# A change to a kernel

A Trainium2 kernel in Tile. Each change is traced through the code before it is run; then its result is given, and at the end why.

## The inputs

From the reference program:

~~~python
D_MODEL = 1024
BATCH = 1
SEQ = 256
DEPTH = 1
HEAD_DIM = 64
ROPE_THETA = 10000.0
EPS = 1e-6
NEG_INF = -1e30
DIL_GROUPS = ((128, 1), (512, 4), (2048, 16))
N_DIL_GROUPS = 3
DIL_HEADS_PER_GROUP = 4
DIL_HEADS = N_DIL_GROUPS * DIL_HEADS_PER_GROUP
DIL_WIDTH = DIL_HEADS * HEAD_DIM
DIL_OUT = DIL_HEADS_PER_GROUP * HEAD_DIM
DIFF_HEADS = D_MODEL // (2 * HEAD_DIM)
DIFF_QK_WIDTH = DIFF_HEADS * 2 * HEAD_DIM
DIFF_V_WIDTH = DIFF_HEADS * 2 * HEAD_DIM
DIFF_Q_BLOCK = 128
N_BRANCHES = 2
GATE_WIDTH = N_BRANCHES * D_MODEL
IN_WIDTH = 3 * DIL_WIDTH + 2 * DIFF_QK_WIDTH + DIFF_V_WIDTH + GATE_WIDTH
IN_SPLITS = (DIL_WIDTH, 2 * DIL_WIDTH, 3 * DIL_WIDTH,
             3 * DIL_WIDTH + DIFF_QK_WIDTH,
             3 * DIL_WIDTH + 2 * DIFF_QK_WIDTH,
             3 * DIL_WIDTH + 2 * DIFF_QK_WIDTH + DIFF_V_WIDTH)
PEER_HEADS = 8
PEER_N_KEYS = 128
PEER_N_EXPERTS = PEER_N_KEYS * PEER_N_KEYS
PEER_TOPK = 16
PEER_QUERY_DIM = 256
PEER_CHUNK = 128
CHUNK = 64
def setup_inputs(seed=0):
    out = dict(first_inputs(seed))
    for name, value in second_inputs(seed + 1).items():
        if name != "x":
            out[name + "_2"] = value
    return out
def setup_inputs(seed=0):
    import zlib
    import numpy as np
    out = dict(_drawn_inputs(seed))
    spreads = {}
    factors = {'norm1_g': 4.375,
     'b_gate': 6.56,
     'qn_a': 7.009,
     'kn_a': 8.0,
     'qn_b': 7.135,
     'kn_b': 8.0,
     'lam_q1': 2.89,
     'lam_q2': 8.0,
     'lam_k2': 4.349,
     'subln_g': 4.967,
     'norm2_g': 2.798,
     'hgrn_norm_2': 3.943,
     'xattn_norm_2': 7.337,
     'mem_norm_2': 3.67,
     'b_group_2': 23.988,
     'b_expert_2': 45.721,
     'final_norm_2': 8.021,
     'ffn_norm_2': 7.932}
    for name, (base, spread) in spreads.items():
        noise = np.random.default_rng([zlib.crc32(name.encode()), seed]).standard_normal(out[name].shape)
        drawn = base * np.exp(spread * noise) if base else spread * noise
        out[name] = __import__('jax').numpy.asarray(drawn.astype(out[name].dtype))
    for name, factor in factors.items():
        out[name] = (out[name] * factor).astype(out[name].dtype)
    return out
~~~

## The kernel

This version passes the check below. Parts that the changes do not touch are left out, as marked.

~~~python
import math
from contextlib import ExitStack
import numpy as np
import concourse.bass as bass
import concourse.tile as tile
from concourse import mybir
F32 = mybir.dt.float32
F32R = mybir.dt.float32r
I32 = mybir.dt.int32
U32 = mybir.dt.uint32
AF = mybir.ActivationFunctionType
OP = mybir.AluOpType
AX = mybir.AxisListType
ET = mybir.EngineType
PSUM = bass.MemoryType.PSUM
# ... lines 16 to 22 stand in the diff
ROWS_A = 8
ROWS_B = 6
_COLS = [("c", 8), ("b_ada", 48), ("norm1_g", 8), ("norm2_g", 8), ("subln_g", 1),
         ("mix_norm", 8), ("xattn_norm", 8), ("mem_norm", 8), ("ffn_norm", 8),
         ("hgrn_norm", 4), ("conv_w", 12), ("hgrn_lb", 8), ("lam", 4)]
COL = {}
NCOL = 0
for _n, _w in _COLS:
    COL[_n] = (NCOL, _w)
    NCOL += _w
_ROWS_A = [("qn_a", 64), ("kn_a", 64), ("qn_b", 64), ("kn_b", 64), ("inv_freq", 32)]
ROWA = {}
NROWA = 0
for _n, _w in _ROWS_A:
# ... lines 37 to 50 left out
def pack(a):
# ... lines 52 to 54 left out
    r["x"] = np.ascontiguousarray(x.reshape(2, 128, D))
    lam = np.zeros((4, 128), np.float32)
    for i, n in enumerate(("lam_q1", "lam_k1", "lam_q2", "lam_k2")):
        lam[i, :64] = a[n][0]
    src = {"c": a["c"][0], "b_ada": a["b_ada"][0], "norm1_g": a["norm1_g"][0], "norm2_g": a["norm2_g"][0],
           "subln_g": a["subln_g"][0], "mix_norm": a["mix_norm_2"][0], "xattn_norm": a["xattn_norm_2"][0],
           "mem_norm": a["mem_norm_2"][0], "ffn_norm": a["ffn_norm_2"][0], "hgrn_norm": a["hgrn_norm_2"][0],
           "conv_w": a["conv_w_2"][0], "hgrn_lb": a["hgrn_lb_2"], "lam": lam}
    r["cols"] = np.concatenate([_cols(src[n]) for n, _ in _COLS], axis=1)
# ... lines 64 to 66 left out
    r["rowsa"] = np.concatenate([_rows(srcr[n]) for n, _ in _ROWS_A], axis=1)
    r["b_gate"] = _rows(a["b_gate"][0])
    r["pos"] = np.ascontiguousarray(a["positions"][0].reshape(2, 128).T)
    r["ident"] = np.eye(128, dtype=np.float32)
# ... lines 71 to 95 left out
    cb, cc, cx, hq, hf, hi, hg = [w[:, i * 512:(i + 1) * 512] for i in range(7)]
# ... lines 97 to 108 left out
    wr = np.concatenate([a["w_group_2"][0], a["w_expert_2"][0]], axis=1)
# ... lines 110 to 120 left out
def build(tc, I, out):
    nc = tc.nc
    V, S, G, PE, SY = nc.vector, nc.scalar, nc.gpsimd, nc.tensor, nc.sync
    es = ExitStack()
    def pool(name, bufs=1, space=None, side=None):
        kw = {}
        if space is not None:
            kw["space"] = space
        if side is not None:
            kw["side"] = side
        return tc.tile_pool(name=name, bufs=bufs, **kw)
    with es:
        const = es.enter_context(pool("const"))
        st = {"behind": (), "ahead": [], "loads": 0}
        def stream(stack, raw, hi, lo, na=None):
            if na:
                st["acc"] = stack.enter_context(pool("acc", na, PSUM))
                st["aux"] = stack.enter_context(pool("aux", 8 - na, PSUM))
            if raw:
                st["raw"] = stack.enter_context(pool("raw", raw))
            if hi:
                st["hi"] = stack.enter_context(pool("hi", hi))
                st["lo"] = stack.enter_context(pool("lo", lo))
        smp = es.enter_context(pool("small", 4))
        dramp = es.enter_context(pool("dram", 1, bass.MemoryType.DRAM))
        def load(src, ring="raw"):
            raw = st[ring].tile([128, 1024], F32, name="raw", tag="raw")
            ins = SY.dma_start(raw, src)
            st["loads"] += 1
            if st["ahead"] and st["loads"] % 4 == 0:
                with tc.issue_after(ins.ins):
                    SY.dma_start(*st["ahead"].pop(0))
            return raw
        def behind():
# ... lines 155 to 172 left out
        def acc():
            return st["acc"].tile([128, 512], F32, name="acc", tag="acc")
        def aux():
            return st["aux"].tile([128, 512], F32, name="aux", tag="aux")
        def small(w, name, dt=F32, bufs=None):
            return smp.tile([128, w], dt, name=name, tag=name, bufs=bufs)
        def split_chunk(x):
            h = st["hi"].tile([128, D], F32R, name="xnh", tag="hi")
            l = st["lo"].tile([128, D], F32R, name="xnl", tag="lo")
            with behind():
                S.copy(h, x)
                return (h, l), V.tensor_sub(l, x, h.bitcast(F32))
        def tok_gen(aT, src, ks, n, use, tail=False):
            j = 1024 // n
            pss = [acc()[:, 0:n] for _ in range(2)]
            def jobs(u, w, c):
                sl = slice(c * 128, (c + 1) * 128)
# ... lines 190 to 206 left out
        def tok_block(aT, src, ks, n=512, tail=False):
            got = []
            for _ in tok_gen(aT, src, ks, n, got.extend, tail):
                pass
            return got
# ... lines 212 to 224 left out
        def split_evac(hl, k0, n, ps, A=None, B=None, tmp=None):
# ... lines 226 to 228 left out
            for i in range(n):
# ... lines 230 to 235 left out
                else:
                    b = B[:, k0 + i:k0 + i + 1]
                    S.activation(hi, p, AF.Identity, bias=b, scale=a)
                    h32 = tmp.tile([128, T], F32, name="h32", tag="h32")
                    V.tensor_scalar(h32, p, a, b, op0=OP.mult, op1=OP.add)
                    V.tensor_sub(lo, h32, hi.bitcast(F32))
        def turn(pss, x, c):
            for q, ps in enumerate(pss):
                for i in range(2):
                    k = 2 * q + i
                    PE.transpose(ps[:, i * T + c * 128:i * T + (c + 1) * 128], x[:, k * 128:(k + 1) * 128], ident)
        def to_T(hl, xs, nk, A=None, B=None, tmp=None):
            for k in range(0, nk, 2):
                ps = aux()
                for c in range(2):
                    turn([ps], xs[c][:, k * 128:], c)
                split_evac(hl, k, 2, ps, A, B, tmp)
        def rstd_of(ssq, w, n):
            ms = small(w, "ms")
            V.tensor_scalar(ms, ssq, 1.0 / n, EPS, op0=OP.mult, op1=OP.add)
            r = small(w, "rstd")
            G.tensor_tensor(r, ms, neghalf[:, 0:w], op=OP.pow)
            return r
        def norm_chunk(x, xn, gain=None):
            sq = small(2, "ssq2")
            for h in range(2):
                hs = slice(h * 512, (h + 1) * 512)
                last = S.activation(xn[:, hs], x[:, hs], AF.Square, accum_out=sq[:, h:h + 1])
            ssq = small(1, "ssq")
            V.tensor_add(ssq, sq[:, 0:1], sq[:, 1:2])
            r = rstd_of(ssq, 1, D)
            if gain is None:
                return last, V.tensor_scalar(xn, x, r, None, op0=OP.mult)
            return last, V.scalar_tensor_tensor(xn, x, r, gain, op0=OP.mult, op1=OP.mult)
        def norm(xs, tmp, name):
            xn = [tmp.tile([128, D], F32, name=f"{name}{c}") for c in range(2)]
            for c in range(2):
                norm_chunk(xs[c], xn[c])
            return xn
        class Turned:
            def __init__(self, xn):
                self.pss, self.xn = None, xn
            def chunk(self, x, c, gain=None):
                st["behind"] = norm_chunk(x, self.xn[c], gain)
                if self.pss is None:
                    self.pss = [aux() for _ in range(4)]
                turn(self.pss, self.xn[c], c)
            def evac(self, hl, A, B, tmp):
                for q, ps in enumerate(self.pss):
                    split_evac(hl, 2 * q, 2, ps, A, B, tmp)
        def hl_tiles(p, nk, name):
# ... lines 287 to 293 stand in the diff
            o, ww = COL[n]
            return cols[:, o + i:o + (ww if w is None else i + w)]
        ident = const.tile([128, 128], F32, name="ident")
        iota = const.tile([128, 128], F32, name="iota")
        before = const.tile([128, 128], F32, name="before")
        neghalf = const.tile([128, 16], F32, name="neghalf")
        V.memset(neghalf, -0.5)
        ones = const.tile([128, 128], F32, name="ones")
        V.memset(ones, 1.0)
        xs = [const.tile([128, D], F32, name=f"x{c}") for c in range(2)]
        csil = const.tile([128, 8], F32, name="csil")
        S.activation(csil, col("c"), AF.Silu)
        mods = const.tile([128, 48], F32, name="mods")
        def ada(v, tmp, row=None, ring="raw"):
            a = tmp.tile([128, D], F32, name="ada", tag="ada", bufs=1)
            for k in range(8):
                raw = load(I["w_ada"][v, k], ring)
                if k == 0:
                    V.tensor_scalar(a, raw, csil[:, 0:1], None, op0=OP.mult)
                else:
                    V.scalar_tensor_tensor(a, raw, csil[:, k:k + 1], a, op0=OP.mult, op1=OP.add)
                yield
            if row is not None:
                for h in range(2):
                    sl = slice(h * 512, (h + 1) * 512)
                    ps = (acc if v < 5 else aux)()
                    PE.matmul(ps, ones, a[:, sl], start=True, stop=True)
                    V.tensor_add(row[:, sl], ps, row[:, sl])
                return
            ps = (acc if v < 5 else aux)()
            for k in range(8):
                PE.matmul(ps[:, k:k + 1], a[:, k * 128:(k + 1) * 128], ones[:, 0:1], start=True, stop=True)
            V.tensor_add(mods[:, v * 8:(v + 1) * 8], ps[:, 0:8], col("b_ada", v * 8, 8))
        def gain_shift(v_sc, gname, name):
            a = const.tile([128, 8], F32, name=name)
            V.tensor_scalar(a, mods[:, v_sc * 8:(v_sc + 1) * 8], 1.0, None, op0=OP.add)
            V.tensor_mul(a, a, col(gname))
# ... lines 331 to 335 left out
        with ExitStack() as ph:
            stream(es, 0, 0, 0, 4)
            stream(ph, 4, 3, 3)
            b1 = ph.enter_context(pool("b1"))
            g1row = b1.tile([128, D], F32, name="g1row")
            oaT = hl_tiles(b1, 2, "oaT")
            obT = hl_tiles(b1, 8, "obT")
# ... lines 343 to 345 left out
            hT = hl_tiles(hTp, 8, "hT")
            with pool("xnp") as xnp, pool("xnt", 2) as t0, pool("rawa", 4) as xnp_a:
# ... lines 348 to 371 left out
                for j in range(16):
                    key(j) if j < 8 else next(vs, 0)
                    if j == 7:
                        xn = norm(xs, xnp, "xm")
# ... lines 376 to 381 left out
            with ExitStack() as ph3:
                b0 = ph3.enter_context(pool("b0"))
                tp = ph3.enter_context(pool("b0t", 2))
# ... lines 385 to 432 left out
                def turn_qk(nb, c, t1):
                    pt = aux()
# ... lines 435 to 439 left out
                def qk(nb, pss):
                    last = None
                    for c in range(2):
                        ps = pss[c].rearrange("p (h e) -> p h e", h=8)
                        sq = tp.tile([128, 8, 64], F32, name="sq", tag="ta")
                        ssq = small(8, "ssq8")
# ... lines 446 to 460 left out
                        last = t1
# ... lines 462 to 508 left out
                def dil_b(j, c, sm, rz):
                    pT = tp.tile([128, 6, 128], F32, name="pT", tag="pT")
                    for q in range(2):
                        pt = aux()
# ... lines 513 to 518 left out
                    po = aux()
# ... lines 520 to 530 left out
                pl = aux()
                PE.matmul(pl[:, 0:2], ones, lamc, start=True, stop=True)
                el = const.tile([128, 2], F32, name="el")
# ... lines 534 to 541 left out
                def diff_a(hp, c):
# ... lines 543 to 553 left out
                    for b, s in ((0, s1), (1, s2)):
                        V.tensor_reduce(nm[:, 2 * b:2 * b + 2], s.rearrange("p (a b) -> p a b", a=2),
                                        axis=AX.X, op=OP.max, negate=True)
                        p[b] = tp.tile([128, 512], F32, name="pd", tag=("ta", "tb")[b])
                        for i in range(2):
                            S.activation(p[b][:, i * 256:(i + 1) * 256], s[:, i * 256:(i + 1) * 256], AF.Exp,
                                         bias=nm[:, 2 * b + i:2 * b + i + 1],
                                         accum_out=z[:, 2 * b + i:2 * b + i + 1])
# ... lines 562 to 566 left out
                    for i in range(2):
                        sl = slice(i * 256, (i + 1) * 256)
# ... lines 569 to 571 left out
                def diff_b(hp, c, a, rz):
                    pt = aux()
                    for i in range(4):
                        PE.transpose(pt[:, i * 128:(i + 1) * 128], a[:, i * 128:(i + 1) * 128], ident)
                    aT = tp.tile([128, 512], F32, name="aT", tag="pT")
                    S.copy(aT, pt)
                    po = aux()
# ... lines 579 to 584 left out
                    sq = tp.tile([128, 256], F32, name="osq", tag="tc")
                    ssq = small(2, "ssqo")
                    for i in range(2):
                        sl = slice(i * 128, (i + 1) * 128)
                        S.activation(sq[:, sl], po[:, sl], AF.Square, scale=rz[:, i:i + 1],
                                     accum_out=ssq[:, i:i + 1])
# ... lines 591 to 593 left out
                    for i in range(2):
                        sl = slice(i * 128, (i + 1) * 128)
# ... lines 596 to 604 left out
                def attention():
                    last = None
                    for kind in (0, 1):
                        for i in range(4):
                            for c in range(2):
# ... lines 610 to 612 left out
                                last = (kind, i, c, *st_)
                                yield
                    diff_b(*last[1:])
                def gate_cols():
                    for nb in range(4):
                        def use(pss, nb=nb):
                            ns = slice(nb * 512, (nb + 1) * 512)
                            for c in (1, 0):
                                sl = gates[c][:, ns]
# ... lines 622 to 638 left out
            tp = ph.enter_context(pool("mixt", 2))
            mixed = [mxp.tile([128, D], F32, name=f"mixed{c}") for c in range(2)]
            for nb in range(2):
                sl = slice(nb * 512, (nb + 1) * 512)
# ... lines 643 to 652 left out
            h2 = [pe_.enter_context(pool(f"h2{c}", side="right")).tile([128, D], F32, name=f"h2{c}") for c in range(2)]
            A2 = gain_shift(4, "norm2_g", "A2")
            def row(cs, new=acc):
                pss = [new() for _ in range(2)]
                for j in range(8):
                    PE.matmul(pss[j // 4][:, j % 4 * 128:(j % 4 + 1) * 128], cs[:, j:j + 1].to_broadcast([128, 128]),
                              ident, start=True, stop=True)
# ... lines 660 to 663 left out
            sq = [small(2, f"ssqh2{c}", bufs=1) for c in range(2)]
            def add_res(c, po, nb):
                sl = slice(nb * 512, (nb + 1) * 512)
# ... lines 667 to 673 left out
            po = tok_block(mT, I["w_out"][1], 8, tail=True)
# ... lines 675 to 677 left out
            for c in range(2):
# ... lines 679 to 681 left out
                ssq = small(1, "ssq")
                V.tensor_add(ssq, sq[c][:, 0:1], sq[c][:, 1:2])
                V.tensor_scalar(h2[c], xs[c], rstd_of(ssq, 1, D), None, op0=OP.mult)
        with pe_ as ph:
# ... lines 686 to 716 left out
            def evac_h2(c, pss):
                cs = slice(c * 128, (c + 1) * 128)
# ... lines 719 to 724 left out
            def query(h, c0, n):
                cs, w = slice(c0 * 128, (c0 + n) * 128), n * 128
# ... lines 727 to 868 left out
            tt = Turned(part)
# ... lines 870 to 872 left out
            def close(c):
                sq = small(2, "ssqcl")
                for i in range(2):
                    hs = slice(i * 512, (i + 1) * 512)
                    V.tensor_mul(part[c][:, hs], vacc[c, i], g2row[:, hs])
                    V.tensor_add(xs[c][:, hs], xs[c][:, hs], part[c][:, hs])
                    S.activation(part[c][:, hs], xs[c][:, hs], AF.Square, accum_out=sq[:, i:i + 1])
                ssq = small(1, "ssq")
                V.tensor_add(ssq, sq[:, 0:1], sq[:, 1:2])
                V.tensor_scalar(part[c], xs[c], rstd_of(ssq, 1, D), None, op0=OP.mult)
            def choices():
                for g in groups[1:]:
                    n = 0
                    for _ in select(*g):
                        n += 1
                        yield
                    for _ in range(16 - n):
# ... lines 890 to 896 left out
            for n in range(0, len(todo), 2):
# ... lines 898 to 903 left out
                if pend is not None:
# ... lines 905 to 907 left out
                    for _ in range(3 if i in (4, 7, 10, 13) else 2):
# ... lines 909 to 911 left out
                    if i == 20:
                        g2r = row(mods[:, 40:48], aux)
                    if i == 22:
                        row_copy(g2row, g2r)
                    if pend[0:3] == (7, 0, 14):
                        before_close(0)
                        close(0)
                    if pend[0:3] == (6, 1, 14):
                        before_close(1)
                pend = (h, c, k, 2, a)
            weights(*pend)
            for i in range(2):
                sums(7, 1, 14 + i)
            close(1)
            tt.pss = [aux() for _ in range(4)]
# ... lines 927 to 933 stand in the diff
            SY.dma_start(kT, kdram.rearrange("j p t -> p j t"))
            SY.dma_start(vx, vdram.rearrange("c p d -> p c d"))
            mx_ = ph.enter_context(ExitStack())
            stream(mx_, 6, 0, 0)
            mp = mx_.enter_context(pool("mix2"))
            yT = hl_tiles(mp, 8, "yT")
            hT = hl_tiles(mp, 8, "hT2")
            tp = mx_.enter_context(pool("mixt2", 2))
            tt.evac(hT, col("mix_norm"), None, tp)
            hg = mx_.enter_context(ExitStack())
            gp = hg.enter_context(pool("hgrn"))
            lev = gp.tile([128, 8, 128], I32, name="lev")
            SY.dma_start(lev, I["levels"])
            lbc = col("hgrn_lb")
            mxl = small(4, "mxl")
            V.tensor_max(mxl, lbc[:, 0:4], lbc[:, 4:8])
            e01 = small(8, "e01")
# ... lines 951 to 958 left out
            V.tensor_scalar(omlb, lb, -1.0, 1.0, op0=OP.mult, op1=OP.add)
# ... lines 960 to 963 left out
            for h in range(4):
                ps = stat_tile(I["w_zq"][h], hT)
                S.activation(P[:, h], ps, AF.Sigmoid)
                V.tensor_scalar(P[:, h], P[:, h], omlb[:, h:h + 1], lb[:, h:h + 1], op0=OP.mult, op1=OP.add)
                S.activation(k4[:, h], ps, AF.Sigmoid, scale=-1.0)
                V.tensor_scalar(k4[:, h], k4[:, h], omlb[:, h:h + 1], None, op0=OP.mult)
            S.activation(P.rearrange("p a b -> p (a b)"), P.rearrange("p a b -> p (a b)"), AF.Ln)
            G.memset(R, 0.0)
            for h in range(4):
                ps = stat_tile(I["w_zq"][4 + h], hT)
                S.copy(q4[:, h], ps)
            vt = gp.tile([128, 2, 512], F32, name="vt2")
            pss = tok_block(hT, I["w_vg"][0], 8)
            for c in range(2):
                S.copy(vt[:, c], pss[c])
            ST = gp.tile([128, 4, 2, 128], F32, name="ST")
            G.memset(ST, 0.0)
            SX = gp.tile([128, 4, 128], F32, name="SX")
            for li, B in enumerate((0, 1, 2, 4, 8, 16, 32, 64, 128)):
# ... lines 983 to 1008 left out
                for hh in range(2):
                    ps = aux()
# ... lines 1011 to 1014 left out
                    V.copy_predicated(ST[:, hh * 2:hh * 2 + 2].rearrange("p a b t -> p (a b) t"),
                                      lev[:, li, None, :].to_broadcast([128, 4, 128]),
                                      ps.rearrange("p (a t) -> p a t", a=4))
            pss = tok_block(hT, I["w_vg"][1], 8)
            for c in range(2):
                sg = tp.tile([128, 512], F32, name="sg", tag="sg")
                S.activation(sg, pss[c], AF.Silu)
                po = aux()
                for h in range(4):
                    hs = slice(h * 128, (h + 1) * 128)
                    if c == 1:
                        PE.matmul(po[:, hs], SX[:, h], vt[:, 0, hs], start=True, stop=False)
                    PE.matmul(po[:, hs], ST[:, h, c], vt[:, c, hs], start=c == 0, stop=True)
                o = tp.tile([128, 4, 128], F32, name="oh", tag="oh")
                ssq = small(4, "ssqh")
                S.activation(o.rearrange("p a b -> p (a b)"), po, AF.Square)
                V.tensor_reduce(ssq, o, axis=AX.X, op=OP.add)
                r = rstd_of(ssq, 4, 128)
                V.tensor_mul(o.rearrange("p a b -> p (a b)"), po, sg)
                V.tensor_mul(o, o, r.unsqueeze(2).to_broadcast([128, 4, 128]))
                if c == 0:
                    oh0 = o
            for h in range(0, 4, 2):
                ps = aux()
                for i in range(2):
                    for c, oc in ((0, oh0), (1, o)):
                        PE.transpose(ps[:, i * T + c * 128:i * T + (c + 1) * 128], oc[:, h + i], ident)
                split_evac((yT[0][:, 4:8], yT[1][:, 4:8]), h, 2, ps, col("hgrn_norm"), None, tp)
            for ct in range(4):
                cc = stat_tile(I["w_conv"][ct], hT)
                ccs = tp.tile([128, T], F32, name="ccs", tag="ccs")
                S.copy(ccs, cc)
                cx = stat_tile(I["w_conv"][4 + ct], hT)
                u = tp.tile([128, T + 2], F32, name="uc", tag="uc")
                G.memset(u[:, 0:2], 0.0)
                V.tensor_mul(u[:, 2:], cx, ccs)
                cv = tp.tile([128, T], F32, name="cv", tag="cv")
                V.tensor_scalar(cv, u[:, 0:T], col("conv_w", ct, 1), None, op0=OP.mult)
                for j in (1, 2):
                    V.scalar_tensor_tensor(cv, u[:, j:j + T], col("conv_w", 4 * j + ct, 1), cv,
                                           op0=OP.mult, op1=OP.add)
                cb = stat_tile(I["w_conv"][8 + ct], hT)
                V.tensor_mul(cv, cb, cv)
# ... lines 1058 to 1064 stand in the diff
                    pss = tok_block(aT, src[nb], 8, tail=nb == 1)
# ... lines 1066 to 1080 stand in the diff
            oT = hl_tiles(qp, 8, "oT")
            sc = 1.0 / 16.0
            for h in range(4):
                for i in range(2):
                    ps = stat_tile(I["w_q"][2 * h + i], hq)
                    S.copy(qT[:, 2 * h + i], ps)
                pT = tp.tile([128, 2, T], F32, name="pTx", tag="pTx")
                pb = aux()
                for c in range(2):
                    s = aux()
                    for i in range(2):
                        PE.matmul(s[:, 0:T], qT[:, 2 * h + i, c * 128:(c + 1) * 128], kT[:, 2 * h + i],
                                  start=i == 0, stop=i == 1)
                    nm = small(1, "nmx")
                    V.tensor_reduce(nm, s[:, 0:T], axis=AX.X, op=OP.max, negate=True)
                    V.tensor_scalar(nm, nm, sc, None, op0=OP.mult)
                    p = tp.tile([128, T], F32, name="px", tag="px")
                    z = small(1, "zx")
                    S.activation(p, s[:, 0:T], AF.Exp, bias=nm, scale=sc, accum_out=z)
                    V.reciprocal(z, z)
                    V.tensor_scalar(p, p, z, None, op0=OP.mult)
                    for m in range(2):
                        PE.transpose(pb[:, m * T + c * 128:m * T + (c + 1) * 128], p[:, m * 128:(m + 1) * 128], ident)
                S.copy(pT.rearrange("p a b -> p (a b)"), pb)
                po = aux()
                for i in range(2):
                    for m in range(2):
# ... lines 1108 to 1149 stand in the diff
            rk = rank[:, None, :].to_broadcast([128, 2, 4])
            def bc4(m):
                return m.unsqueeze(2).to_broadcast([128, 2, 4])
            def first_max(p, name):
                m = small(2, name + "v")
                V.tensor_reduce(m, p, axis=AX.X, op=OP.max)
                oh = mp.tile([128, 2, 4], F32, name=name)
                V.tensor_tensor(oh, p, bc4(m), op=OP.is_equal)
                V.tensor_mul(oh, oh, rk)
                r = small(2, name + "r")
                V.tensor_reduce(r, oh, axis=AX.X, op=OP.max)
                V.tensor_tensor(oh, rk, bc4(r), op=OP.is_equal)
                return oh, m
            def exps(x, m, name):
                p = mp.tile([128, 2, 4], F32, name=name)
                V.tensor_sub(p, x, bc4(m))
# ... lines 1166 to 1173 stand in the diff
                             oh[:, c, None, :].to_broadcast([128, 4, 4]))
# ... lines 1175 to 1215 stand in the diff
            cxf = cx.rearrange("p c g e -> p c (g e)")
            def back(pairs):
                for j in pairs:
                    ps = aux()
                    for c in range(2):
                        PE.transpose(ps[:, c * 128:(c + 1) * 128], Pm[:, c, j * 128:(j + 1) * 128].bitcast(F32),
                                     ident)
                    (S.copy if j % 2 == 0 else V.tensor_copy)(PT[:, j], ps[:, 0:T])
            def place_weights(j0):
                ps = aux()
                for j in range(4):
                    for c in range(2):
                        PE.matmul(ps[:, 2 * j:2 * j + 2], Pm[:, c, (j0 + j) * 128:(j0 + j + 1) * 128].bitcast(F32),
                                  cxf[:, c, 2 * (j0 + j):2 * (j0 + j) + 2], start=c == 0, stop=c == 1)
                for i in range(2):
                    p = slice(i * 64, (i + 1) * 64)
                    V.tensor_copy(cw[p, j0:j0 + 4], ps[p, 0:8].rearrange("p (j i) -> p i j", i=2)[:, i])
            def wide(src):
                raw = st["raw"].tile([128, 2048], F32, name="raw", tag="raw")
                SY.dma_start(raw, src)
                return raw
            def up_gate(j, between):
                hid = tp.tile([128, 512], F32, name="hid", tag="hid")
                sgt = tp.tile([128, 512], F32, name="sgt", tag="sgt", bufs=1)
                for which in range(2):
                    ps = aux()
                    for u in range(4):
                        w = wide(I["w_gu"][j, which, u])
                        for i in range(2):
                            k = 2 * u + i
                            for e in range(2):
                                PE.matmul(ps[e * 64:(e + 1) * 64], XT[:, k, (2 * j + e) * 64:(2 * j + e + 1) * 64],
                                          w[:, (2 * e + i) * 512:(2 * e + i + 1) * 512], start=k == 0, stop=k == 7)
                        if which == 0 and u == 1:
# ... lines 1250 to 1252 left out
                    else:
                        V.scalar_tensor_tensor(hid, ps, cw[:, j:j + 1], sgt, op0=OP.mult, op1=OP.mult)
                return hid
            def turn(hid):
                ps = aux()
                for f in range(4):
                    PE.transpose(ps[:, f * 128:(f + 1) * 128], hid[:, f * 128:(f + 1) * 128], ident)
                hT = tp.tile([128, 512], F32, name="hTm", tag="hTm")
                S.copy(hT, ps)
                return hT
            def down(j, hT):
                Y = [aux() for _ in range(2)]
                for f in range(4):
                    w = wide(I["w_dn"][j, f])
                    for h in range(2):
                        for e in range(2):
                            PE.matmul(Y[h][e * 64:(e + 1) * 64], hT[:, f * 128 + e * 64:f * 128 + (e + 1) * 64],
                                      w[:, e * 1024 + h * 512:e * 1024 + (h + 1) * 512], start=f == 0, stop=f == 3)
                ys = []
                for h in range(2):
                    yh = tp.tile([128, 512], F32R, name=f"yh{h}", tag=f"yh{h}", bufs=1)
                    yl = tp.tile([128, 512], F32R, name=f"yl{h}", tag=f"yl{h}", bufs=1)
                    split(yh, yl, Y[h])
                    ys.append((yh, yl))
                return ys
            def to_tokens(j, ys, out_):
                for h in range(2):
                    for c in range(2):
                        for p in range(2):
                            PE.matmul(out_[c, h], PT[:, j, c * 128:(c + 1) * 128], ys[h][p], start=j == 0 and p == 0,
                                      stop=j == 7 and p == 1)
            def experts(late):
# ... lines 1285 to 1290 stand in the diff
                        to_tokens(j - 2, box.pop("y"), out_)
                for j in range(9):
                    if j < 8:
                        box[j] = up_gate(j, lambda j=j: between(j))
# ... lines 1295 to 1301 stand in the diff
                for c in range(2):
# ... lines 1303 to 1341 stand in the diff
            o = [tp.tile([128, D], F32, name="of", tag="of") for c in range(2)]
            ssq = [small(1, f"ssqf{c}") for c in range(2)]
            S.activation(o[0], xs[0], AF.Square, accum_out=ssq[0])
            V.tensor_tensor_reduce(o[1], xs[1], xs[1], scale=1.0, scalar=0.0, op0=OP.mult, op1=OP.add,
                                   accum_out=ssq[1])
            for c in range(2):
                r = rstd_of(ssq[c], 1, D)
                for h in range(2):
                    hs = slice(h * 512, (h + 1) * 512)
                    V.scalar_tensor_tensor(o[c][:, hs], xs[c][:, hs], r, final[:, hs], op0=OP.mult, op1=OP.mult)
                    (SY if h == 0 else S).dma_start(out[0, c * 128:(c + 1) * 128, hs], o[c][:, hs])
def kernel(**inputs):
    import concourse.bacc as _bacc
    from concourse.bass_utils import run_bass_kernel_spmd as _run
# ... lines 1356 to 1359 left out
    o = nc.dram_tensor("out_0_dram", (1, T, D), mybir.dt.from_np(np.dtype("float32")), kind="ExternalOutput").ap()
# ... lines 1361 to 1364 left out
~~~

## The check

Each version is built for the chip and then run in the instruction-level simulator with its race detector on. The run must end, and the outputs must be finite and agree with the reference within bounds. A version can fail by a data race, a semaphore race, a deadlock, NaN or inf, wrong values, a read of memory that it has not written, or a refusal by the build. The simulator fills memory that was never written with NaN and refuses most reads of bytes that still belong to an earlier tile. Tile gives a tile its slot at its first write; tiles of one tag take their slots in the order in which the code first writes them, while other ready work may be reordered; a deadlock over slots is found when the kernel is built. The race detector takes semaphore waits and drains, with what follows from them, as order. Queue order serves between TensorE's matmuls and transposes, except in the row-tile case below; on another engine it does not order a compute instruction's write after an earlier compute instruction's read, whatever the distance. It also counts as data races, when nothing orders them, two engines on one PSUM bank and 32-partition quadrant, reads included; two matmuls from different row tiles of one tiling mode into one bank and quadrant; and two Pool instructions in which different Q7 cores both read or both write the same 16 partitions, the cores being counted from each operand's start partition. A wait on an engine's compute instruction covers its earlier compute instructions. Most reads of SBUF or PSUM bytes last written under another tensor's name are refused, padding included.

## Change 1, to the kernel above

~~~diff
--- before.py
+++ after.py
@@ -16,7 +16,7 @@
 EPS = 1e-6
 T = 256
 D = 1024
-MOE_RAW = 10
+MOE_RAW = 11
 GL_STEP = 1
 ADA_STEP = 2
 A_N = 14
@@ -287,7 +287,6 @@
             return tuple(p.tile([128, nk, T], F32R, name=name + x, tag=name + x) for x in "hl")
         cols = const.tile([128, NCOL], F32, name="cols")
         SY.dma_start(cols, I["cols"])
-        xd = dramp.tile([2, 128, D], F32, name="xd")
         kdram = dramp.tile([8, 128, T], F32, name="kdram")
         vdram = dramp.tile([2, 128, D], F32, name="vdram")
         def col(n, i=0, w=None):
@@ -927,7 +926,7 @@
             for c in range(2):
                 turn(tt.pss, part[c], c)
         with ExitStack() as ph:
-            stream(es, 0, 3, 3)
+            stream(ph, 0, 3, 3)
             kvp = ph.enter_context(pool("kv"))
             kT = kvp.tile([128, 8, T], F32, name="kT")
             vx = kvp.tile([128, 2, D], F32, name="vx")
@@ -1058,7 +1057,7 @@
                 S.copy(yT[0][:, ct], cv)
                 V.tensor_sub(yT[1][:, ct], cv, yT[0][:, ct].bitcast(F32))
             hg.close()
-            def add_out(aT, src, gain=None, then=None):
+            def add_out(aT, src):
                 tt = Turned(pair("l"))
                 for nb in range(2):
                     sl = slice(nb * 512, (nb + 1) * 512)
@@ -1066,15 +1065,14 @@
                     for c in range(2):
                         V.tensor_add(xs[c][:, sl], pss[c], xs[c][:, sl])
                         if nb == 1:
-                            tt.chunk(xs[c], c, gain)
-                            if then is not None:
-                                then(tt, c)
+                            tt.chunk(xs[c], c)
                 return tt
             tt = add_out(yT, I["w_out2"])
             mx_.close()
             qp = ph.enter_context(pool("xat"))
             tp = ph.enter_context(pool("xatt", 2))
-            hq = hl_tiles(qp, 8, "hq")
+            hqp = es.enter_context(pool("hqp", side="right"))
+            hq = hl_tiles(hqp, 8, "hq")
             tt.evac(hq, col("xattn_norm"), None, tp)
             st["raw"] = es.enter_context(pool("rawm", MOE_RAW, side="right"))
             qT = qp.tile([128, 8, T], F32, name="qT", tag="qT")
@@ -1108,42 +1106,62 @@
                         PE.matmul(po[:, i * T:(i + 1) * T], vx[:, m, (2 * h + i) * 128:(2 * h + i + 1) * 128],
                                   pT[:, m], start=m == 0, stop=m == 1)
                 split_evac(oT, 2 * h, 2, po, None, None, tp)
-            ffn = tp.tile([128, D], F32, name="ffn", tag="ffn", bufs=1)
-            SY.dma_start(ffn, I["ffn"])
-            wr = qp.tile([128, 160], F32, name="wr")
+            wr = qp.tile([128, 8, 20], F32, name="wr")
             br = qp.tile([128, 20], F32, name="br")
-            SY.dma_start(wr, I["w_route"])
+            SY.dma_start(wr, I["w_route"].rearrange("p (k n) -> p k n", k=8))
             SY.dma_start(br, I["b_route"])
+            gcol = col("ffn_norm")
+            V.tensor_mul(wr, wr, gcol.unsqueeze(2).to_broadcast([128, 8, 20]))
             lg = small(40, "lg", bufs=1).rearrange("p (a b) -> p a b", a=2)
-            hT = qp.tile([128, 8, T], F32, name="hT3", tag="qT")
-            def logits(tt, c):
+            xT = qp.tile([128, 8, T], F32, name="xT3", tag="qT")
+            sq = [small(2, f"ssqr{c}", bufs=1) for c in range(2)]
+            xhl = [[t.rearrange("p k t -> p (k t)")[:, c * D:(c + 1) * D] for t in hq] for c in range(2)]
+            pls = {}
+            def add_half(c, nb, po):
+                sl = slice(nb * 512, (nb + 1) * 512)
+                V.tensor_add(xs[c][:, sl], po, xs[c][:, sl])
+                pt = aux()
+                for i in range(4):
+                    k = 4 * nb + i
+                    PE.transpose(pt[:, i * 128:(i + 1) * 128], xs[c][:, k * 128:(k + 1) * 128], ident)
+                sj = tp.tile([128, 512], F32, name="sj", tag="sj")
+                S.activation(sj, xs[c][:, sl], AF.Square, accum_out=sq[c][:, nb:nb + 1])
                 cs = slice(c * 128, (c + 1) * 128)
-                if c == 1:
-                    xhl.append(split_chunk(tt.xn[0])[0])
-                for q, ps in enumerate(tt.pss):
-                    last = S.copy(hT[:, 2 * q:2 * q + 2, cs], ps.rearrange("p (a t) -> p a t", a=2)[:, :, cs])
-                pl = acc()
-                for k in range(8):
-                    PE.matmul(pl[:, 0:20], hT[:, k, cs], wr[:, k * 20:(k + 1) * 20], start=k == 0, stop=k == 7)
-                if c == 0:
-                    V.tensor_add(lg[:, c], pl[:, 0:20], br)
-                    return
-                st["behind"] = (last, st["behind"][1])
-                hl, last = split_chunk(tt.xn[1])
-                xhl.append(hl)
-                with tc.issue_after(last.ins):
-                    V.tensor_add(lg[:, c], pl[:, 0:20], br)
-            xhl = []
-            tt = add_out(oT, I["w_o"], ffn, logits)
+                (V.tensor_copy if nb == 1 else S.copy)(xT[:, 4 * nb:4 * nb + 4, cs],
+                                                       pt.rearrange("p (a t) -> p a t", a=4))
+            def logits(c, nb):
+                if nb == 0:
+                    pls[c] = aux()[:, 0:20]
+                cs = slice(c * 128, (c + 1) * 128)
+                for k in range(4 * nb, 4 * nb + 4):
+                    PE.matmul(pls[c], xT[:, k, cs], wr[:, k], start=k == 0, stop=k == 7)
+            def scaled(c):
+                ssq = small(1, "ssq")
+                V.tensor_add(ssq, sq[c][:, 0:1], sq[c][:, 1:2])
+                r = rstd_of(ssq, 1, D)
+                V.scalar_tensor_tensor(lg[:, c], pls[c], r, br, op0=OP.mult, op1=OP.add)
+                S.activation(xhl[c][0], xs[c], AF.Copy, scale=r)
+                return r
+            for c, po in enumerate(tok_block(oT, I["w_o"][0], 8)):
+                add_half(c, 0, po)
+            po = tok_block(oT, I["w_o"][1], 8, tail=True)
+            for c in range(2):
+                logits(c, 0)
+            rs = []
+            for c in range(2):
+                add_half(c, 1, po[c])
+                logits(c, 1)
+                rs.append(scaled(c))
+            def lows(c):
+                return V.scalar_tensor_tensor(xhl[c][1], xs[c], rs[c], xhl[c][0].bitcast(F32), op0=OP.mult,
+                                              op1=OP.subtract)
         with ExitStack() as ph:
             mp = ph.enter_context(pool("moe"))
             XT = mp.tile([128, 8, 1024], F32, name="XT")
             final = mp.tile([128, D], F32, name="final")
             SY.dma_start(final, I["final"])
+            lows(0)
             tp = ph.enter_context(pool("moet", 2))
-            xn = tt.xn
-            for c in range(2):
-                G.dma_start(xd[c], xn[c])
             rank = mp.tile([128, 4], F32, name="rank")
             for i in range(4):
                 V.memset(rank[:, i:i + 1], 4.0 - i)
@@ -1166,8 +1184,6 @@
                 S.activation(p, p, AF.Exp)
                 return p
             oh, gmax = first_max(lg[:, :, 0:4], "goh")
-            gex = exps(lg[:, :, 0:4], gmax, "gex")
-            gz = small(2, "gz")
             sel = mp.tile([128, 2, 4, 4], F32, name="sel")
             for c in range(2):
                 V.tensor_mul(sel[:, c], lg[:, c, 4:20].rearrange("p (g e) -> p e g", g=4),
@@ -1175,41 +1191,41 @@
             el = mp.tile([128, 2, 4], F32, name="el4")
             V.tensor_reduce(el, sel, axis=AX.X, op=OP.add)
             o1, m1 = first_max(el, "eo1")
-            ex = exps(el, m1, "ex")
-            ex2 = mp.tile([128, 2, 4], F32, name="ex2")
-            V.scalar_tensor_tensor(ex2, o1, -4.0, ex, op0=OP.mult, op1=OP.add)
-            o2, p2 = first_max(ex2, "eo2")
-            V.tensor_add(o1, o1, o2)
+            el2 = mp.tile([128, 2, 4], F32, name="el2")
+            V.scalar_tensor_tensor(el2, o1, -1e30, el, op0=OP.mult, op1=OP.add)
+            o2, _ = first_max(el2, "eo2")
+            o12 = mp.tile([128, 2, 4], F32, name="o12")
+            V.tensor_add(o12, o1, o2)
             M = mp.tile([128, 2, 4, 4], F32, name="M")
             for c in range(2):
                 V.tensor_mul(M[:, c], oh[:, c].unsqueeze(2).to_broadcast([128, 4, 4]),
-                             o1[:, c, None, :].to_broadcast([128, 4, 4]))
+                             o12[:, c, None, :].to_broadcast([128, 4, 4]))
             Mf = M.rearrange("p c g e -> p c (g e)")
             ps = aux()
-            PE.matmul(ps[:, 0:16], before, Mf[:, 0], start=True, stop=True)
-            PE.matmul(ps[:, 16:32], before, Mf[:, 1], start=True, stop=False)
+            PE.matmul(ps[:, 0:32], before, M.rearrange("p c g e -> p (c g e)"), start=True, stop=False)
             PE.matmul(ps[:, 16:32], ones, Mf[:, 0], start=False, stop=True)
-            PE.matmul(ps[:, 32:48], ones, Mf[:, 0], start=True, stop=False)
-            PE.matmul(ps[:, 32:48], ones, Mf[:, 1], start=False, stop=True)
             pos = mp.tile([128, 2, 16], F32, name="pos16")
             V.scalar_tensor_tensor(pos, Mf, -1024.0, ps[:, 0:32].rearrange("p (c x) -> p c x", c=2),
                                    op0=OP.mult, op1=OP.add)
             V.tensor_scalar(pos, pos, 1024.0, None, op0=OP.add)
             Pm = mp.tile([128, 2, 1024], F32R, name="Pm")
-            def one_hots(c, x0):
-                V.tensor_tensor(Pm[:, c, x0 * 64:(x0 + 8) * 64].rearrange("p (x s) -> p x s", x=8),
-                                iota[:, None, 0:64].to_broadcast([128, 8, 64]),
-                                pos[:, c, x0:x0 + 8].unsqueeze(2).to_broadcast([128, 8, 64]), op=OP.is_equal)
-            def gather(xhl, half):
-                hs = slice(half * 512, (half + 1) * 512)
+            def one_hots(c, q):
+                V.tensor_tensor(Pm[:, c, q * 256:(q + 1) * 256].rearrange("p (x s) -> p x s", x=4),
+                                iota[:, None, 0:64].to_broadcast([128, 4, 64]),
+                                pos[:, c, 4 * q:4 * q + 4].unsqueeze(2).to_broadcast([128, 4, 64]), op=OP.is_equal)
+            def gather(q):
+                hs = slice(q * 256, (q + 1) * 256)
                 for k in range(8):
                     ks = slice(k * 128, (k + 1) * 128)
-                    ps = aux()
+                    ps = aux()[:, 0:256]
                     for c in range(2):
                         for p in range(2):
                             PE.matmul(ps, xhl[c][p][:, ks], Pm[:, c, hs], start=c == 0 and p == 0,
                                       stop=c == 1 and p == 1)
-                    (S.copy if k % 2 == 0 else V.tensor_copy)(XT[:, k, hs], ps)
+                    if k % 2 == 0:
+                        S.mul(XT[:, k, hs], ps, gcol[:, k:k + 1])
+                    else:
+                        V.tensor_scalar(XT[:, k, hs], ps, gcol[:, k:k + 1], None, op0=OP.mult)
             PT = mp.tile([128, 8, T], F32R, name="PT")
             cw = mp.tile([128, 8], F32, name="cw")
             cx = mp.tile([128, 2, 4, 4], F32, name="cx")
@@ -1285,6 +1301,8 @@
                 out_ = {(c, h): acc() for c in range(2) for h in range(2)}
                 box = {}
                 def between(j):
+                    if j == 0:
+                        late[0]()
                     if j - 1 in box:
                         box["h"] = turn(box.pop(j - 1))
                     if "y" in box:
@@ -1295,7 +1313,7 @@
                     else:
                         between(j)
                     if j == 0:
-                        late()
+                        late[1]()
                     else:
                         box["y"] = down(j - 1, box.pop("h"))
                 to_tokens(7, box.pop("y"), out_)
@@ -1303,39 +1321,48 @@
                     for h in range(2):
                         hs = slice(h * 512, (h + 1) * 512)
                         V.tensor_add(xs[c][:, hs], out_[c, h], xs[c][:, hs])
-            def places(xhl, half):
+            def places(q):
                 for c in range(2):
-                    one_hots(c, 8 * half)
-                gather(xhl, half)
-            def backs(half):
-                back(range(4 * half, 4 * half + 4))
-                place_weights(4 * half)
-            def others(xhl):
-                places(xhl, 1)
-                backs(1)
-            places(xhl, 0)
-            tot = mp.tile([128, 1], F32, name="tot")
-            toti = mp.tile([128, 1], I32, name="toti")
-            V.tensor_reduce(tot, ps[:, 32:48], axis=AX.X, op=OP.max)
-            V.tensor_copy(toti, tot)
+                    one_hots(c, q)
+                gather(q)
+            def others():
+                places(1)
+                back(range(4))
+                for q in (2, 3):
+                    places(q)
+                place_weights(4)
+                back(range(4, 8))
+            for c in range(2):
+                one_hots(c, 0)
+            lows(1)
+            gather(0)
+            gex = exps(lg[:, :, 0:4], gmax, "gex")
+            ex = exps(el, m1, "ex")
+            gz = small(2, "gz")
             V.tensor_reduce(gz, gex, axis=AX.X, op=OP.add)
-            V.tensor_scalar(p2, p2, 1.0, None, op0=OP.add)
+            V.tensor_mul(ex, ex, o12)
+            p2 = small(2, "p2")
+            V.tensor_reduce(p2, ex, axis=AX.X, op=OP.add)
             V.tensor_mul(p2, p2, gz)
             V.reciprocal(p2, p2)
             V.tensor_mul(ex, ex, bc4(p2))
             for c in range(2):
                 V.tensor_mul(cx[:, c], M[:, c], ex[:, c, None, :].to_broadcast([128, 4, 4]))
-            backs(0)
-            experts(lambda: others(xhl))
+            ps = aux()
+            PE.matmul(ps[:, 0:16], ones, Mf[:, 0], start=True, stop=False)
+            PE.matmul(ps[:, 0:16], ones, Mf[:, 1], start=False, stop=True)
+            tot = mp.tile([128, 1], F32, name="tot")
+            toti = mp.tile([128, 1], I32, name="toti")
+            V.tensor_reduce(tot, ps[:, 0:16], axis=AX.X, op=OP.max)
+            V.tensor_copy(toti, tot)
+            experts((lambda: place_weights(0), others))
             n_max = nc.values_load(toti[0:1, 0:1], min_val=0, max_val=T)
             st["behind"] = ()
             def more(r):
                 with tc.If(n_max > 64 * r):
                     V.tensor_scalar(pos, pos, -64.0, None, op0=OP.add)
-                    xo = [split_chunk(load(xd[c]))[0] for c in range(2)]
-                    places(xo, 0)
-                    backs(0)
-                    experts(lambda: others(xo))
+                    places(0)
+                    experts((lambda: place_weights(0), others))
                     if r < 3:
                         more(r + 1)
             more(1)
~~~

### Trace

1. The hunks, in order.
 - MOE_RAW goes from 10 to 11.
 - The DRAM tile xd is removed.
 - The hi and lo streams move from es to ph.
 - add_out loses gain and then.
 - hq moves to pool hqp on the right side.
 - The router is rewritten: wr becomes [128, 8, 20] times gcol, and new xT (tag qT), ssqr tiles, xhl views over hq, pls, add_half, logits, scaled and lows appear.
 - The top-2 choice works on el2, and the count matmul is fused.
 - one_hots and gather work on quarters of Pm (256 columns), with a gain on the XT write.
 - experts takes a pair of late functions.
 - The driver order of places, back and place_weights changes.

2. Space. wide makes a raw slot 2048*4 = 8 KiB, so MOE_RAW adds 8 KiB. The expert phase loses hi and lo (24 KiB) and gains hq, 2*8*256*4 = 16 KiB, so it is about level. The attention phase gains 8 KiB of raw and 4 KiB of sj (two slots) and loses 4 KiB of ffn. The total cannot be formed, since pools are left out. No refusal follows from what is printed.

3. Pool order: does hq outlive its use? `hqp = es.enter_context(pool("hqp", side="right"))` is opened before rawm on the same side and stays until es ends, so the xhl views are valid in the expert phase. The removed es-level hi and lo had late users in `split_chunk(load(xd[c]))` and in the `xhl` that `logits` filled by `split_chunk`, and those lines are gone too.

4. Router weights. `V.tensor_mul(wr, wr, gcol...)` follows the DMA into wr under the same name, and gcol is a slice of cols, loaded at the start. Logits are (x @ (g*w))*r + br, which equals the old (x*r*g) @ w + br. `V.scalar_tensor_tensor(lg[:, c], pls[c], r, br, ...)` has one PSUM tensor input; the PSUM page limits a VectorE instruction to one, so it is legal.

5. PSUM in the router: can a transpose clear an open logits group? aux has 8-4 = 4 slots. The order is pt(0,0), pt(1,0), pls[0], pls[1], pt(0,1), pt(1,1). pls takes two slots and pt(0,1), pt(1,1) use the two that the S.copy reads free. Each tile is a full bank of 512 fp32, so a transpose never touches the pls bank. pls[0] is finished by `logits(0, 1)` before scaled(0) reads it. No slot cycle is seen.

6. xhl. `t.rearrange("p k t -> p (k t)")[:, c * D:(c + 1) * D]` cuts 2048 columns into two 1024-wide halves. scaled writes the high part after the query matmuls that read hq, on the same tile, so Tile holds the WAR. lows(0) and lows(1) read xs before experts adds to xs. rs holds two of the four rstd slots, and no rstd_of call is printed between. The low parts are both written before gather(0): `lows(0)` at the phase start, `lows(1)` just ahead of it.

7. Count matmul. `before` over 32 columns with start=True sets the bits; then `PE.matmul(ps[:, 16:32], ones, Mf[:, 0], start=False, ...)` adds onto set bits. Columns 0:16 hold the chunk 0 count and columns 16:32 the chunk 1 count plus the total of chunk 0. This matches the old values. The later `ps = aux()` for tot is its own bank, with a complete start and stop group.

8. Quarter indices. One expert has 64 slots, and one_hots(c, q) writes `Pm[:, c, q * 256:(q + 1) * 256]`: q=0 gives 0:256 (experts 0 to 3), q=1 gives 256:512, q=3 gives 768:1024. gather(q) writes the same columns of XT. up_gate(0) reads XT columns 0:128, covered by gather(0).

9. Who writes Pm before place_weights(0)? The driver runs `one_hots(c, 0)` for both c, `lows(1)` and `gather(0)`, builds cx, then calls `experts((lambda: place_weights(0), others))`. Pm so far holds only columns 0:256 per chunk.
 In the loop, j=0 calls `up_gate(0, lambda j=j: between(j))`. The call of `between` sits under `if which == 0 and u == 1:`, in lines left out. hid reads `cw[:, j:j+1]` inside the same up_gate, and between(0) is the only place printed that fills it, by `late[0]()`. The other late function runs after up_gate returns: `if j == 0: late[1]()`.

10. place_weights(0) by hand. Its body is unchanged: `for j in range(4)`, operand `Pm[:, c, (j0 + j) * 128:(j0 + j + 1) * 128]`. j=0 reads 0:128 and j=1 reads 128:256, both written. j=2 reads 256:384 and j=3 reads 384:512. Their writer is one_hots(c, 1), inside `places(1)`, the first line of `others`, which is late[1]. So the read is traced ahead of the write. Tile sees no earlier write to depend on and orders the later one_hots behind this read as a WAR. No schedule can repair it.
 In the old code `places(xhl, 0)` wrote `x0 * 64:(x0 + 8) * 64`, that is 0:512, before `backs(0)`; halving the piece lost columns 256:512.

11. What the bytes are. Pm is a fresh tile in pool moe, placed over space that earlier phases' pools used. Columns 256:512 either still belong to an earlier tile, and the read is refused, or were never written and hold NaN. Both are a read of memory this version has not written.

12. The remaining places. others does places(1), back(0..3), places(2), places(3), place_weights(4) and back(4..7), so each reads written columns. In `more`, Pm is already full, but place_weights(0) would use columns 256:512 left from the previous round: a stale weight fault, met only in a later round. S.mul and V.tensor_scalar on XT take a [128, 1] scale, an ordinary pointer operand.

13. Weighing. The read in step 10 is certain on every schedule and comes in the first expert pass; the stale columns of step 12 come later and only when more than 64 tokens meet one expert. Space in the attention phase is unproven either way. The forecast is that the simulator will stop at the matmul of place_weights(0) with j=2, on Pm columns not yet written.

Verdict before the run: it reads memory that it has not written, or goes out of bounds (chance of passing: 4 in 100).

### Result

The version read memory that it had not written, or went out of bounds.

~~~text
RuntimeError: Attempt to read data for sbuf tensor Pm_9318 (id: 1968) accessed memory that's potentially conflicting with
  - vx_7285 (line 932, 
~~~

## Trying a fix

Step 10 found it: `place_weights(0)` reads `Pm` columns 256:512 before `one_hots(c, 1)` writes them. The message's `Pm_9318` is that tile; `vx_7285`, with line 932, is the earlier tile on its bytes, and the text is cut there. Pairwise weights match the quarters.

~~~diff
--- before.py
+++ after.py
@@ -1240,5 +1240,5 @@
             def place_weights(j0):
                 ps = aux()
-                for j in range(4):
+                for j in range(2):
                     for c in range(2):
                         PE.matmul(ps[:, 2 * j:2 * j + 2], Pm[:, c, (j0 + j) * 128:(j0 + j + 1) * 128].bitcast(F32),
@@ -1246,5 +1246,5 @@
                 for i in range(2):
                     p = slice(i * 64, (i + 1) * 64)
-                    V.tensor_copy(cw[p, j0:j0 + 4], ps[p, 0:8].rearrange("p (j i) -> p i j", i=2)[:, i])
+                    V.tensor_copy(cw[p, j0:j0 + 2], ps[p, 0:4].rearrange("p (j i) -> p i j", i=2)[:, i])
             def wide(src):
                 raw = st["raw"].tile([128, 2048], F32, name="raw", tag="raw")
@@ -1328,8 +1328,9 @@
             def others():
                 places(1)
+                place_weights(2)
                 back(range(4))
                 for q in (2, 3):
                     places(q)
-                place_weights(4)
+                    place_weights(2 * q)
                 back(range(4, 8))
             for c in range(2):
~~~

`place_weights(0)` now reads only columns 0:256. The calls with 2, 4 and 6 each follow their quarter's `places` and fill `cw` before `up_gate(2)`, `up_gate(4)` and `up_gate(6)`; `more` uses the same functions, so its stale read closes too. Each pass takes two more short-lived `aux` tiles, with no added SBUF. A second fault in later expert work or in the bounds remains possible, but the build and the router already got through. Chance of passing: 86 in 100.

The patched version passed the check.

The run confirms that the build and all reads, races and values pass with two-trip `place_weights`; no chip ran it. It cures the fault: each call reads only its own quarter's columns of `Pm`, already written. The early start on one quarter stays; two more `aux` tiles per pass are the price. `more` is mended by the same functions, though nothing printed shows whether the run took that path, and no run tested any hunk alone.

## Why change 1 failed

In straight code, a read that needs a tile's data must have a writer ahead of it: Tile there orders a read only after writes that the code has already made, so a later write cannot serve it. The refusal itself comes from the check's statement.

Before the change, `places(xhl, 0)` wrote 0:512 ahead of `backs(0)`, which protected the four trips of `place_weights`.

On a chip (not run) the code's order would put vx leftovers into cw columns 2:4, giving wrong weights for experts 4 to 7.

The trace in hindsight. Steps 9 and 10 decided it, and both hold. Step 9 took the place of `between` inside up_gate from left-out lines, but `late[0]()` has no other printed caller and `late[1]()` follows up_gate, so the order stands. The result settles step 11's alternative: the bytes were refused as an earlier tile's, not met as NaN. It also settles step 2's open space total, since the version was built and run.

To carry over. When a producer is cut into smaller pieces, recompute the column range of every consumer that comes before the last piece, and check that each range has a writer issued before it.
